# A change to a kernel

A Trainium2 kernel in raw Bass. Each change is traced through the code before it is run; then its result is given, and at the end why.

## The inputs

From the reference program:

~~~python
D_MODEL = 2048
BATCH = 1
SEQ = 256
DEPTH = 2
S5_WIDTH = D_MODEL // 2
S5_GROUP = 16
S5_GROUPS = S5_WIDTH // S5_GROUP
S5_STATE = 64
DA_HEADS = 8
DA_HEAD_DIM = 64
DA_V_DIM = 2 * DA_HEAD_DIM
DA_WIDTH = DA_HEADS * DA_V_DIM
E_IN = 2 * S5_WIDTH + 4 * DA_WIDTH
E_OUT = S5_WIDTH + DA_WIDTH
FOX_HEADS = 16
FOX_HEAD_DIM = D_MODEL // FOX_HEADS
FOX_WIDTH = FOX_HEADS * FOX_HEAD_DIM
O_IN = 4 * FOX_WIDTH + FOX_HEADS
Q_BLOCK = 128
N_EVEN = (DEPTH + 1) // 2
N_ODD = DEPTH // 2
EPS = 1e-6
kernel_name = "hybrid_s5_diffattn_fox_block"
~~~

The reference program's inputs, by name, type and shape:

~~~text
x: float32 [1, 256, 2048]
e_norm: float32 [1, 2048]
e_w_in: float32 [1, 2048, 6144]
e_w_out: float32 [1, 2048, 2048]
s5_lambda_re: float32 [1, 64, 64]
s5_lambda_im: float32 [1, 64, 64]
s5_log_dt: float32 [1, 64]
s5_b_re: float32 [1, 64, 64, 16]
s5_b_im: float32 [1, 64, 64, 16]
s5_c_re: float32 [1, 64, 16, 64]
s5_c_im: float32 [1, 64, 16, 64]
s5_d: float32 [1, 1024]
s5_w_glu: float32 [1, 1024, 1024]
s5_b_glu: float32 [1, 1024]
da_q_norm: float32 [1, 128]
da_k_norm: float32 [1, 128]
da_lambda_q1: float32 [1, 64]
da_lambda_k1: float32 [1, 64]
da_lambda_q2: float32 [1, 64]
da_lambda_k2: float32 [1, 64]
da_out_norm: float32 [1, 128]
o_norm: float32 [1, 2048]
o_w_in: float32 [1, 2048, 8208]
o_b_f: float32 [1, 16]
o_w_out: float32 [1, 2048, 2048]
fox_q_norm: float32 [1, 128]
fox_k_norm: float32 [1, 128]
~~~

## The kernel

This version passes the check below. Parts that the changes do not touch are left out, as marked.

~~~python
from contextlib import ExitStack
import math
import numpy as np
import concourse.bass as bass
from concourse import mybir
F32 = mybir.dt.float32
F32R = mybir.dt.float32r
I32 = mybir.dt.int32
ALU = mybir.AluOpType
ACT = mybir.ActivationFunctionType
AX = mybir.AxisListType
P = 128
# ... lines 13 to 15 left out
KT = D // P
CW = 512
UK = 2
UNITS = KT // UK
RING = 4
# ... lines 21 to 23 left out
GP = 32
HOP = 4
NCH = T // HOP
TB = 8
TH = TB // 2
DA_PAIRS = 4
# ... lines 30 to 43 left out
CH_Z = CH_DA + 2 * DA_PAIRS
# ... lines 45 to 50 left out
FREE_Z = FREE_DA + DA_PAIRS
# ... lines 52 to 88 left out
class Count:
    def __init__(self, sem):
        self.sem, self.base, self.local, self.it, self.per = sem, 0, 0, None, 0
    def enter(self, it, per):
        self.it, self.per, self.local = it, per, 0
# ... lines 94 to 96 left out
        self.it, self.local = None, 0
    def inc(self, ins):
        ins.then_inc(self.sem, 1)
# ... lines 100 to 106 left out
def build(nc, d, out_dram):
    ctx = ExitStack()
    with ctx:
        def sb(name, shape, dt=F32):
            return ctx.enter_context(nc.sbuf_tensor(name, shape, dt))
        def sem(name):
            return ctx.enter_context(nc.semaphore(name))
# ... lines 114 to 118 left out
        with nc.sbuf_tensor("early", [P, 4, CT * T], F32) as early:
# ... lines 120 to 123 left out
        uz = sb("uz", [P, KT, T])
# ... lines 125 to 217 left out
        b_n = carve("scr", 2, GP, 16)
        c_n = carve("scr", 2, CT, 2 * 64).rearrange("p r a (g n) -> p r a g n", g=2)
        prm = [carve("scr", GP) for _ in range(20)]
        iot = carve("scr", 5 * P)
        junk = uz[:, 0:CT, :].rearrange("p a t -> p (a t)")
        assert used["scr"] <= main0
        used["scr"] = main0
        flat = carve("scr", main1 - main0)
        tab_t = [x.rearrange("p r n -> p (r n)").rearrange("p (i c) -> p i c", i=TB) for x in prod]
        bt = [flat[:, 4096 + 512 * k:4608 + 512 * k].rearrange("p (a h) -> p a h", a=GP) for k in range(2)]
        ca_t = flat[:, 3072:3456].rearrange("p (i k h) -> p i k h", i=TB, k=HOP - 1)
        cc = [flat[:, at:at + 512].rearrange("p (i k h) -> p i k h", i=TB, k=HOP) for at in (3840, 4480)]
        b_f, p_f = (x.rearrange("p r n -> p (r n)").rearrange("p (i f n) -> p i f n", i=TB, f=2) for x in (b_t, p_of))
        st_b = flat[:, 0:1024].rearrange("p (x f n) -> p x f n", x=2 * DA_PAIRS, f=2)
        st_p = flat[:, 1024:1280].rearrange("p (g r n) -> p g r n", g=2, r=2)
        prod_f = [x.rearrange("p r n -> p (r n)").rearrange("p (i n) -> p i n", i=TB) for x in prod]
        made = [prod_f[0], p_f[:, :, 0, :]]
        phc = carve("scr", 4, GP + 2)
        with nc.sbuf_tensor("mg", [P, TB, NCH], F32) as mg:
            pass
        wf2 = sb("wf2", [P, KT, 32], F32R)
        phr = sb("phr", [P, GP], F32R)
        ph_hi, ph_lo, mag_all, ph_all = (phc[:, k, 0:GP] for k in range(4))
        fox = uz.rearrange("p k t -> p (k t)").rearrange("p (c t n) -> p c t n", c=4, t=NT)
        q_f, k_f, v_f, z_f = (fox[:, c] for c in range(4))
        keep = res.rearrange("p t n -> p (t n)")
        ca = keep[:, 0:2048].rearrange("p (r i k h) -> p r i (k h)", r=2, i=TB, k=HOP)
        near = keep[:, 2048:3072].rearrange("p (i n) -> p i n", i=TB)
        b0 = keep[:, 3072:3584].rearrange("p (r i h) -> p r i h", r=2, i=TB)
        pw = keep[:, 3584:3904].rearrange("p (r k i) -> p r k i", r=2, k=5)
        sin_t, u4, cos_t = (early[:, k, :].rearrange("p (i c) -> p i c", i=GP) for k in (0, 2, 3))
        bc_all = early[:, 1, :].rearrange("p (b f n) -> p b f n", b=DA_PAIRS, f=4)
        bank = [ctx.enter_context(nc.psum_tensor(f"bank{i}", [P, CW], F32)) for i in range(8)]
        acc = [bank[0:2], bank[2:4]]
        trb, scb, xb, yb = bank[4], bank[5], bank[6], bank[7]
        out0_acc = [[xb, yb], acc[1], acc[0], acc[1]]
        raw_in = [sem(f"raw_in{i}") for i in range(RING)]
        raw_half, hi_half, lo_half, first_half = (sem(n) for n in ("raw_half", "hi_half", "lo_half", "first_half"))
        hi_done = sem("hi_done")
        lo_done = sem("lo_done")
        unit_used = sem("unit_used")
        acc_free = [sem("acc_free0"), sem("acc_free1")]
        x_in = [sem(f"x_in{k}") for k in range(UNITS)]
        rows_in, par_in, bc_in, s5_in, wf_in, res_in = (sem(n) for n in
            ("rows_in", "par_in", "bc_in", "s5_in", "wf_in", "res_in"))
        out_done = sem("out_done")
        pool_const, tile_ps, tile_hi, tile_lo = (sem(n) for n in
            ("pool_const", "tile_ps", "tile_hi", "tile_lo"))
        ssq_done, r_done, diag_done, rbc_ps, rbc_done = (sem(n) for n in
            ("ssq_done", "r_done", "diag_done", "rbc_ps", "rbc_done"))
        prm_rows, prm_ps, prm_ld, prm_exp, prm_ang, prm_trig = (sem(n) for n in
            ("prm_rows", "prm_ps", "prm_ld", "prm_exp", "prm_ang", "prm_trig"))
# ... lines 270 to 276 stand in the diff
            ("c_in", "bp_ps", "bp_sb", "p_out", "b_out", "bt_in", "made_done"))
        xin_sb, near_ps, near_sb, x_ps, x_read, h_done, y_ps = (sem(n) for n in
            ("xin_sb", "near_ps", "near_sb", "x_ps", "x_read", "h_done", "y_ps"))
        b0_done, hold_done = sem("b0_done"), sem("hold_done")
        gelu_done, s5_hi, s5_lo, v_out = sem("gelu_done"), sem("s5_hi"), sem("s5_lo"), sem("v_out")
        bias_in = sem("bias_in")
        qk_sq, qk_ss, qk_rn, qk_ready = sem("qk_sq"), sem("qk_ss"), sem("qk_rn"), sem("qk_ready")
        qkt_ps, qkt_sb, sc_ps, sc_max, p_exp, p_ready, pt_ps, pt_sb = (sem(n) for n in
            ("qkt_ps", "qkt_sb", "sc_ps", "sc_max", "p_exp", "p_ready", "pt_ps", "pt_sb"))
        pv_ps, pv_ssq, pv_rn, y_ready, yt_ps, yt_hi, yt_lo = (sem(n) for n in
            ("pv_ps", "pv_ssq", "pv_rn", "y_ready", "yt_ps", "yt_hi", "yt_lo"))
        rows_out, decay_done, fox_cq = (sem(n) for n in ("rows_out", "decay_done", "fox_cq"))
        decay_in = [sem(f"decay_in{k}") for k in range(FOX_GROUPS)]
        b_rows = nc.dram_tensor("b_rows", (TB, 16, 2 * DA_PAIRS, 2 * 64), F32).ap()
        p_rows = nc.dram_tensor("p_rows", (HOP, GP, 2, 2 * 64), F32).ap()
        decay_rows = nc.dram_tensor("decay_rows", (FOX_GROUPS * FOX_HEADS, T), F32).ap()
        glu_half = sem("glu_half")
        glu_sig, glu_y0, glu_y, glu_hi, glu_lo, silu_done = (sem(n) for n in
            ("glu_sig", "glu_y0", "glu_y", "glu_hi", "glu_lo", "silu_done"))
        x1_done, x1_kept, x1_ps, x1_hi, x1_lo, x1_ssq, r2_done, r2_sum = (sem(n) for n in
            ("x1_done", "x1_kept", "x1_ps", "x1_hi", "x1_lo", "x1_ssq", "r2_done", "r2_sum"))
        f_sbuf, f_tps = sem("f_sbuf"), sem("f_tps")
        wf_hi, wf_lo, f_ps, f_z, f_abs, f_exp1, f_ln, f_ls, c_ps, c_done = (sem(n) for n in
            ("wf_hi", "wf_lo", "f_ps", "f_z", "f_abs", "f_exp1", "f_ln", "f_ls", "c_ps", "c_done"))
        dve_link, act_link, pool_link = (Count(sem(n)) for n in ("dve_link", "act_link", "pool_link"))
        lambda_done = sem("lambda_done")
        def head_no(a, h):
            return 2 * a + h
        def score_no(a, k):
            return 4 * a + k
        def fox_no(i, h):
            return FOX_HEADS * i + (2 * DA_PAIRS + h)
        def fox_score(i, h):
            return FOX_HEADS * i + (4 * DA_PAIRS + h)
        def s5_at(n, s, i):
            return s + 2 * UNITS * (n - 1 - i)
        def place(eng, at):
            return at if isinstance(at, int) else eng.snap(at)
        def unit_rows(w, kt0, n=UK):
            return w.rearrange("(k p) n -> p k n", p=P)[:, kt0:kt0 + n, :]
        block = ctx.enter_context(nc.Block())
        @block.sync
        def _(sp):
            def load(c, j, src):
                dst = raw[:, j % RING, :]
                if isinstance(c, int) and (c, j) == (0, 0):
                    sp.dma_start(dst[:, 0:CW], src[:, 0, :]).then_inc(raw_half, 16)
                    sp.dma_start(dst[:, CW:2 * CW], src[:, 1, :]).then_inc(raw_in[0], 32)
                elif len(src.shape) == 3:
                    sp.dma_start(dst.rearrange("p (k n) -> p k n", k=src.shape[1]), src).then_inc(raw_in[j % RING], 32)
                else:
                    dst = dst.rearrange("p (k b n) -> p k b n", k=UK, b=2)
                    for k in range(UK):
                        sp.dma_start(dst[:, k, :, :], src[:, k, :, :]).then_inc(raw_in[j % RING], 16)
            def chunk(c, cols, rot_kt=0):
                for j in range(UNITS):
                    src = cols(j)
# ... lines 334 to 336 left out
                    load(c, j, src)
# ... lines 338 to 347 left out
            def p_load(i, k):
# ... lines 349 to 351 left out
                for g in range(2):
                    src = p_rows[k, TB * i:TB * i + TB, g, :].rearrange("(o i) m -> o i m", o=1)
                    sp.dma_start(p_f[rows_of(k, g)].rearrange("p i f n -> p i (f n)"), src.to_broadcast([16, TB, 2 * 64]))\
                        .then_inc(bt_in, 16)
            def b_load(i, k):
# ... lines 357 to 359 left out
                for g in range(2):
                    src = b_rows[:, :, 2 * i + g, :].rearrange("i h m -> h i m")
                    sp.dma_start(b_f[rows_of(k, g)].rearrange("p i f n -> p i (f n)"), src).then_inc(bt_in, 16)
# ... lines 363 to 391 left out
            steps_of(w_e, 2 * S5W, S5W, CH_DA, DA_PAIRS)
# ... lines 393 to 395 left out
            sp.wait_ge(y_ps, DA_PAIRS)
# ... lines 397 to 414 left out
        def _(pe):
# ... lines 416 to 460 left out
            def chunk_start(pair, free):
                pe.wait_ge(acc_free[pair], free + 1)
# ... lines 463 to 542 left out
            def fox_qk_turn(i, h):
                n = fox_no(i, h)
                if h == 0:
                    pe.wait_ge(qk_ready, 4 * i + (2 * DA_PAIRS + 4))
# ... lines 547 to 570 left out
            def fox_values(i, h):
                pe.wait_ge(pt_sb, fox_no(i, h) + 1)
                pe.wait_ge(y_ready, fox_no(i, h) + 1)
                if h == 0:
                    pe.wait_ge(acc_free[0], 2 * i + (FREE_FOX + 3))
# ... lines 576 to 584 left out
                    mm = nc.tensor.transpose(xb[:, t * P:(t + 1) * P], y_o[:, h % 2, t, :], ident)
                mm.then_inc(yt_ps, 1)
            def fox_early(i, s):
                if s in FOX_QKT:
                    fox_qk_turn(i, FOX_QKT[s])
                if s in FOX_SC:
                    fox_scores(i, FOX_SC[s])
                if s in FOX_PT:
                    fox_p_turn(i, FOX_PT[s])
            def fox_late(i, s, at_pv, at_pt, at_yt):
                if s in at_yt:
                    fox_y_turn(i, at_yt[s])
                if s in at_pv:
                    fox_values(i, at_pv[s])
                if s in at_pt:
                    fox_p_turn(i, at_pt[s])
            def p_rows_turn():
                pe.wait_ge(pw_done, 1)
                for r in range(2):
                    mm = nc.tensor.transpose(scb[:, r * P:(r + 1) * P], pw[:, r, 1:HOP + 1, :].rearrange("p k i -> p (k i)"), ident)
                mm.then_inc(bp_ps, 1)
            def b_rows_turn(half):
                if half == 0:
                    pe.wait_ge(bc_b, 1)
                pe.wait_ge(bc_c, half + 1)
                for b in range(2):
                    for r in range(2):
                        at = (2 * r + b) * P
                        mm = nc.tensor.transpose((trb, scb)[half][:, at:at + P], bc_all[:, 2 * half + b, r, :], ident)
                mm.then_inc(bp_ps, 1)
            def s5_near(i, h):
                if h == 0:
                    if i:
                        pe.wait_ge(gelu_done, i)
                    pe.wait_ge(cc_done, 2 * i + 2)
                    pe.wait_ge(b0_done, i + 1)
                    pe.wait_ge(dd_done, i + 1)
                else:
                    pe.wait_ge(qkt_sb, head_no(i, 1) + 1)
                    if i:
                        pe.wait_ge(x_read, 2 * i)
                o = (xb, yb)[h]
                for e in range(TH):
                    t, at = TH * h + e, e * 64
                    for r in range(2):
                        nc.tensor.matmul(o[0:32, at:at + 64], b0[:, r, t, :],
                                         cc[r][:, t, :, :].rearrange("p k h -> p (k h)"), start=r == 0, stop=False)
                    mm = nc.tensor.matmul(o[0:32, at:at + 16], ident[:, 32 * e:32 * e + 32],
                                          diag_d[:, h, :], start=False, stop=True)
                mm.then_inc(near_ps, 1)
            def s5_in_x(i, h):
                pe.wait_ge(near_sb, 2 * i + (h + 1))
# ... lines 637 to 642 stand in the diff
                    for r in range(2):
                        at = r * (TH * NCH) + e * NCH
                        for c in (slice(0, 64), slice(64, P)):
                            mm = nc.tensor.matmul(o[c, at:at + NCH], xin[:, t, r, c], u4[:, TB * i + t, :],
                                                  start=True, stop=True)
                mm.then_inc(x_ps, 1)
            def tokens_at(h, k, e, first):
                at = (HOP * h + k) * NCH
                return xb[32 * e:32 * e + 32, at + first:at + NCH]
            def s5_out_near(i):
                pe.wait_ge(x_read, 2 * i + 1)
                pe.wait_ge(near_sb, 2 * i + 2)
                for h in range(2):
                    for k in range(HOP):
                        for e in range(TH):
                            t = TH * h + e
                            nc.tensor.matmul(tokens_at(h, k, e, 0), near[:, t, 32 * k:32 * k + 32], u4[:, TB * i + t, :],
                                             start=h == 0 and k == 0, stop=False, skip_group_check=True)
            def s5_out_y(i, h):
                pe.wait_ge(h_done, 2 * i + (h + 1))
                if h == 0:
                    pe.wait_ge(ca_done, i + 1)
                for k in range(HOP):
                    for r in range(2):
                        for e in range(TH):
                            mm = nc.tensor.matmul(tokens_at(h, k, e, 1), ca[:, r, TH * h + e, 32 * k:32 * k + 32],
                                                  hst[h][:, r, e * NCH:(e + 1) * NCH - 1], start=False, stop=r == 1,
                                                  skip_group_check=True)
                if h:
                    mm.then_inc(y_ps, 1)
            def beside(n, s, heads):
                s5(n, s)
                for a, at in heads:
                    attention(a, at)
            def s5(n, s):
                for i in range(DA_PAIRS):
                    at = s5_at(n, s, i)
                    for h in range(2):
                        if NEAR_SLOT[h] == at:
                            s5_near(i, h)
                    for h in range(2):
                        if X_SLOT[h] == at:
                            s5_in_x(i, h)
                    if YN_SLOT == at:
                        s5_out_near(i)
                    for h in range(2):
                        if Y_SLOT[h] == at:
                            s5_out_y(i, h)
            pe.wait_ge(pool_const, 1)
            pe.wait_ge(rows_in, 16)
            nc.tensor.transpose(xb[:, 0:16], rows_e, ident[0:16, 0:16]).then_inc(prm_ps, 1)
            def tiles(b):
# ... lines 695 to 712 left out
            def c_turn(k):
                if k == 0:
                    pe.wait_ge(c_twice, 1)
# ... lines 716 to 757 left out
            for i in range(DA_PAIRS):
                step(i, i == 0)
            for c in range(2):
                chunk_start(c, FREE_Z)
                for j in range(UNITS):
                    cols_unit(CH_Z + c, j, (xh, xl), lambda a: UK * j + a, acc[c], UK, CW)
                    beside(DA_PAIRS, c * UNITS + j, [(DA_PAIRS - 1, c * UNITS + j)])
            glu_banks = [acc[0][0], acc[0][1], acc[1][0], acc[1][1]]
            pe.wait_ge(s5_lo, DA_PAIRS)
# ... lines 767 to 769 left out
            def x1_turn(n):
                pe.wait_ge(x1_done, 2 * (n + 1))
                if n == 0:
                    pe.wait_ge(yt_lo, 2 * DA_PAIRS + 1)
# ... lines 774 to 783 left out
            for n in range(4):
# ... lines 785 to 788 left out
                for j in range(UNITS):
                    if n == 0 and j == 0:
                        pe.wait_ge(yt_lo, 2 * DA_PAIRS + 1)
# ... lines 792 to 864 left out
                c, j = c + 1, j - UNITS
            act.wait_ge(raw_in[j % RING], c * 64 + (32 * (j // RING) + 32))
            act.wait_ge(unit_used, c * UNITS + (j - RING + 2)) if not (isinstance(c, int) and c * UNITS + j < RING) else None
            nc.scalar.activation(wh[:, j % RING, :], raw[:, j % RING, :], ACT.Copy).then_inc(hi_done, 1)
        def split_lo(dve, c, j):
            if j >= UNITS:
                c, j = c + 1, j - UNITS
            dve.wait_ge(hi_done, c * UNITS + (j + 1))
            nc.vector.tensor_tensor(wl[:, j % RING, :], raw[:, j % RING, :],
                                    wh[:, j % RING, :].bitcast(F32), ALU.subtract).then_inc(lo_done, 1)
        @block.scalar
        def _(act):
            link = act_link.inc
            def bc(src, n):
                return src.rearrange("(a n) -> a n", a=1).to_broadcast([P, n])
            act.dma_start(rows_e, d["e_norm"][0].rearrange("(a n) -> a n", n=P)).then_inc(rows_in, 16)
            small = [(rows[at:at + n, :], d[name][0].rearrange("(a n) -> a n", n=P), par_in) for at, name, n in
                     ((0, "o_norm", 16), (16, "s5_d", 8), (24, "s5_b_glu", 8), (32, "da_q_norm", 1),
                      (33, "da_k_norm", 1), (34, "fox_q_norm", 1), (35, "fox_k_norm", 1), (36, "da_out_norm", 1))]
            small += [(lamr_r, d["s5_lambda_re"][0].rearrange("(a b) p -> a (b p)", b=2), par_in),
                      (lami_r, d["s5_lambda_im"][0].rearrange("(a b) p -> a (b p)", b=2), par_in),
                      (ldt_in, d["s5_log_dt"][0].rearrange("(a b) -> a b", b=2), par_in),
                      (bf, bc(d["o_b_f"][0], 16), par_in)]
            matrices = [(b_n[:, at, :, :], d[name][0].rearrange("(a b) p h -> (b p) a h", b=2), s5_in)
                      for at, name in ((0, "s5_b_re"), (1, "s5_b_im"))]
            small += [(lamv[:, k, :], bc(d[name][0], 64), bc_in) for k, name in
                      enumerate(("da_lambda_q1", "da_lambda_k1", "da_lambda_q2", "da_lambda_k2"))]
            matrices += [(c_n[:, at, :, 0, :], d[name][0].rearrange("(a b) h p -> (b h) a p", b=8), c_in)
                      for at, name in ((0, "s5_c_re"), (1, "s5_c_im"))]
            def tiles_up(b):
                act.wait_ge(tile_ps, b + 1)
                for e in range(2):
                    kt = 2 * b + e
                    nc.scalar.activation(xh[:, kt, :], bank[4 + b % 2][:, e * T:(e + 1) * T],
                                         ACT.Copy, scale=e_col[:, kt:kt + 1]).then_inc(tile_hi, 1)
            def squares(t):
                nc.scalar.activation(junk, res[:, t, :], ACT.Square, accum_out=ssq[:, t:t + 1]).then_inc(ssq_done, 1)
                act.wait_ge(ssq_done, t + 1)
            act.wait_ge(prm_ps, 1)
            nc.scalar.activation(e_col, xb[:, 0:16], ACT.Copy).then_inc(prm_ld, 1)
            act.wait_ge(prm_ld, 1)
            tiles_up(0)
            act.wait_ge(raw_half, 16)
            nc.scalar.activation(wh[:, 0, 0:CW], raw[:, 0, 0:CW], ACT.Copy).then_inc(hi_half, 1)
            act.wait_ge(raw_in[0], 32)
            nc.scalar.activation(wh[:, 0, CW:2 * CW], raw[:, 0, CW:2 * CW], ACT.Copy).then_inc(hi_done, 1)
            tiles_up(1)
            for j in range(1, LEAD):
                split_hi(act, 0, j)
            def chunk_tokens(half, k):
                act.wait_ge(acc_free[half], 2)
                s, q = k // 4, k % 4
# ... lines 917 to 923 stand in the diff
                for g in range(2):
                    at = slice(64 * g, 64 * g + 64)
                    src = bank[4 + k][at, :].rearrange("p (b i g h) -> p b i g h", b=2, g=2, h=16)[:, :, :, g, :]
                    dst = bc_all[at, 2 * (k % 2):2 * (k % 2) + 2, 2 + k // 2, :].rearrange("p b (i h) -> p b i h", h=16)
                    ins = nc.scalar.activation(dst, src, ACT.Copy, scale=1.0 if k < 2 else -1.0)
                ins.then_inc(bc_c, 1)
            def table(k):
                half = slice(TB * k, TB * k + TB)
                act.wait_ge(tab_ang, k + 1)
                nc.scalar.activation(cos_t[:, half, :], sin_t[:, half, :], ACT.Abs).then_inc(tab_abs, 1)
                nc.scalar.activation(sin_t[:, half, :], sin_t[:, half, :], ACT.Sin, scale=SIN_SCALE)
                act.wait_ge(tab_abs, k + 1)
                nc.scalar.activation(cos_t[:, half, :], cos_t[:, half, :], ACT.Sin, scale=-SIN_SCALE, bias=half_pi)\
                    .then_inc(tab_done, 1)
            def rows_out_of(k):
                act.wait_ge(bp_ps, k + 1)
                if k == 0:
                    nc.scalar.activation(st_p, scb[:, 0:2 * P].rearrange("p (r g n) -> p g r n", r=2, g=2), ACT.Copy).then_inc(bp_sb, 1)
                else:
                    nc.scalar.activation(st_b[:, 4 * k - 4:4 * k, :, :].rearrange("p x f n -> p f x n"),
                                         (trb, scb)[k - 1][:, :].rearrange("p (f x n) -> p f x n", f=2, x=4), ACT.Copy).then_inc(bp_sb, 1)
            def s5_spread(i, r):
                act.wait_ge(made_done, 2 * i + (r + 1))
                if r == 0:
                    act.wait_ge(x_ps, 2 * i)
                    act.wait_ge(group_done, 1)
                for g in range(2):
                    ins = nc.scalar.activation(xin[:, :, r, 64 * g:64 * g + 64], made[r],
                                               ACT.Copy, scale=of_group[:, g:g + 1])
                ins.then_inc(xin_sb, 1)
            def s5_near(i, h):
                act.wait_ge(near_ps, 2 * i + (h + 1))
                if h == 0:
                    act.wait_ge(y_ps, i) if i else act.wait_ge(zeros, 1)
                    act.wait_ge(group_done, 1)
                src = (xb, yb)[h][0:32, 0:256].rearrange("p (i k c) -> p i k c", i=TH, k=HOP)
                for s in range(HOP):
                    dst = near[32 * s:32 * s + 32, TH * h:TH * h + TH, :].rearrange("p i (k g c) -> p i k g c", k=HOP, g=2)
                    for g in range(2):
                        ins = nc.scalar.activation(dst[:, :, HOP - 1 - s:HOP, g, :], src[:, :, 0:s + 1, :], ACT.Copy,
                                                   scale=of_group[0:32, g:g + 1])
                ins.then_inc(near_sb, 1)
            def s5_own(i):
                if i:
                    act.wait_ge(y_ps, i)
                    act.wait_ge(near_ps, 2 * i)
                else:
                    act.wait_ge(zeros, 1)
                    act.wait_ge(bc_b, 1)
                    act.wait_ge(bc_c, 4)
                for r in range(2):
                    nc.scalar.activation(cc[r][:, :, 0, :], bc_all[:, i, 2 + r, :].rearrange("p (i h) -> p i h", h=16), ACT.Copy)
# ... lines 976 to 985 left out
            def s5_pad(i, r):
# ... lines 987 to 990 left out
                for g in range(2):
                    at = slice(64 * g, 64 * g + 64)
                    dst = ca[at, r, :, :].rearrange("p i (k h) -> p (i k) h", k=HOP)[:, :, 16 * g:16 * g + 16]
                    ins = nc.scalar.activation(dst, cc[r][at].rearrange("p i k h -> p (i k) h"), ACT.Copy)
                if r:
                    ins.then_inc(ca_done, 1)
            def s5_gelu(i):
                act.wait_ge(y_ps, i + 1)
                src = xb[:, :].rearrange("p (k s c) -> p k s c", k=2, s=HOP)
                dst = uz[:, 2 * i:2 * i + 2, :].rearrange("p k (c s) -> p k s c", s=HOP)
                nc.scalar.activation(dst, src, ACT.Gelu_apprx_tanh).then_inc(gelu_done, 1)
            def s5_high(i):
                act.wait_ge(gelu_done, i + 1)
                nc.scalar.activation(yh[:, 2 * i:2 * i + 2, :], uz[:, 2 * i:2 * i + 2, :], ACT.Copy).then_inc(s5_hi, 1)
            def s5(n, s):
                for i in range(DA_PAIRS):
                    at = s5_at(n, s, i)
                    if TABLE_SLOT == at:
                        table(i)
                    if OWN_SLOT == at:
                        s5_own(i)
                    if HOLD_SLOT == at:
                        s5_hold(i)
                    for r in range(2):
                        if SPREAD_SLOT[r] == at:
                            s5_spread(i, r)
                    for h in range(2):
                        if PAD_SLOT[h] == at:
                            s5_pad(i, h)
                        if NEAR_SLOT[h] + 1 == at:
                            s5_near(i, h)
                    if GELU_SLOT == at:
                        s5_gelu(i)
                    if HIGH_SLOT == at:
                        s5_high(i)
            def params(c, j):
                if (c, j) == (1, 3):
                    act.wait_ge(prm_ps, 2)
                    nc.scalar.activation(colp[:, 16:53], xb[:, 160:197], ACT.Copy).then_inc(prm_ld, 1)
                if (c, j) == (1, 5):
                    act.wait_ge(prm_ang, 1)
                    nc.scalar.activation(prm[3], prm[2], ACT.Exp).then_inc(prm_exp, 1)
                if (c, j) == (1, 6):
                    act.wait_ge(prm_ang, 2)
                    nc.scalar.activation(mag_all, prm[4], ACT.Exp, scale=float(HOP))
                    nc.scalar.activation(prm[9], prm[4], ACT.Exp).then_inc(prm_exp, 1)
                    act.wait_ge(lambda_done, 1)
                    nc.scalar.activation(lt[:, 2:4], lt[:, 0:2], ACT.Exp).then_inc(prm_exp, 1)
                    act.wait_ge(prm_ang, 3)
                    nc.scalar.activation(prm[11], prm[10], ACT.Sin, scale=SIN_SCALE).then_inc(prm_trig, 1)
                    nc.scalar.activation(prm[13], prm[10], ACT.Abs).then_inc(prm_trig, 1)
                    act.wait_ge(prm_trig, 2)
                    nc.scalar.activation(prm[12], prm[13], ACT.Sin, scale=-SIN_SCALE, bias=half_pi).then_inc(prm_trig, 1)
            for c in range(2):
                for j in range(UNITS):
                    if c == 0 and j + TLEAD < UNITS:
                        tiles_up(j + TLEAD)
                    split_hi(act, c, j + LEAD)
                    if c == 0:
                        for dst, src, arrived in small[2 * j:2 * j + 2]:
                            act.dma_start(dst, src).then_inc(arrived, 16)
                        if 5 <= j < 5 + NT:
                            squares(j - 5)
                    else:
                        if j % 2 == 0:
                            dst, src, arrived = matrices[j // 2]
                            act.dma_start(dst, src).then_inc(arrived, 16)
                        params(c, j)
                        if j >= 3:
# ... lines 1060 to 1066 stand in the diff
                if s - 1 in B_TURN:
                    rows_out_of(s - B_TURN[0])
                if 4 <= s < 8:
                    c_out(s - 4)
            def gate():
                act.wait_ge(acc_free[1], FREE_FOX + 1)
                nc.scalar.activation(uz[:, CT:2 * CT, :], uz[:, CT:2 * CT, :], ACT.Silu).then_inc(silu_done, 1)
            def qk_out(i):
                act.wait_ge(unit_used, i * (2 * UNITS) + (UNITS * (CH_DA + 1) + 1))
                if not (isinstance(i, int) and i == 0):
                    act.wait_ge(qkt_ps, i * 2)
                nc.scalar.activation(qk[:, 0, :], acc[0][0][:, :], ACT.Copy, scale=r_tok[:, 0:1])
                nc.scalar.activation(qk[:, 1, :], acc[0][1][:, :], ACT.Copy, scale=r_tok[:, 1:2]).then_inc(acc_free[0], 1)
            def qk_square(i, t):
                first = isinstance(i, int) and i == 0
                act.wait_ge(acc_free[0], i + (FREE_DA + 2))
                if t or not first:
                    act.wait_ge(qk_ss, i * NT + t)
                if t == 0 and not first:
                    act.wait_ge(p_ready, i * 2)
                nc.scalar.activation(s_sb[:, 1:4:2, 0:T], qk[:, t, :].rearrange("p (a b) -> p a b", a=2), ACT.Square)\
                    .then_inc(qk_sq, 1)
            def v_out_of(i):
                act.wait_ge(unit_used, i * (2 * UNITS) + (UNITS * (CH_DA + 2) + 1))
                if not (isinstance(i, int) and i == 0):
                    act.wait_ge(y_ready, i * 2 + 1)
                for t in range(NT):
                    ins = nc.scalar.activation(vz[:, t, 0:T], acc[1][t][:, 0:T], ACT.Copy, scale=r_tok[:, t:t + 1])
                ins.then_inc(v_out, 1)
            def z_out(i):
                act.wait_ge(v_out, i + 1)
                for t in range(NT):
                    ins = nc.scalar.activation(vz[:, t, T:2 * T], acc[1][t][:, T:2 * T], ACT.Silu, scale=r_tok[:, t:t + 1])
                ins.then_inc(acc_free[1], 1)
            def qkt_out(a, h):
                act.wait_ge(qkt_ps, head_no(a, h) + 1)
                o = (trb, yb)[h]
                nc.scalar.activation(qkt[:, h, 0, :], o[:, 0:T], ACT.Copy, scale=g_qk[0][:, 0:1])
                nc.scalar.activation(qkt[:, h, 1, :], o[:, T:2 * T], ACT.Copy, scale=g_qk[0][:, 1:2]).then_inc(qkt_sb, 1)
            def far_bias(a, h):
                if h == 0:
                    act.wait_ge(qk_ss, NT * (a + 1))
                    if a:
                        act.wait_ge(pt_ps, head_no(a, 0))
                nc.scalar.activation(s_sb[:, 2 * h:2 * h + 2, :],
                                     dist.rearrange("p (c n) -> p c n", c=1).to_broadcast([P, 2, 3 * P]), ACT.Copy,
                                     scale=2.0 ** -(head_no(a, h) + 1)).then_inc(bias_in, 1)
            def exps(a, k):
                act.wait_ge(sc_max, score_no(a, k) + 1)
                for t, o, w in ((0, T, P), (1, 0, T)):
                    ins = nc.scalar.activation(s_sb[:, k, o:o + w], s_sb[:, k, o:o + w], ACT.Exp, scale=-1.0,
                                               bias=nmax[:, 2 * k + t:2 * k + t + 1],
# ... lines 1119 to 1173 left out
            def fox_out(i, c):
# ... lines 1175 to 1187 left out
                ins.then_inc(acc_free[c % 2], 1)
            def fox_square(i, b, t):
                if t == 0:
                    act.wait_ge(acc_free[b], 2 * i + (FREE_FOX + 2))
                act.wait_ge(qk_ss, 4 * i + (2 * DA_PAIRS + 2 * b + t - 1))
# ... lines 1193 to 1247 left out
            act.wait_ge(slopes, 2)
            for i in range(DA_PAIRS):
                step(i, i == 0, setup if i == 0 else None)
            for s in range(2 * UNITS):
                s5(DA_PAIRS, s)
                attention(DA_PAIRS - 1, s)
# ... lines 1254 to 1258 left out
            def glu_up(n):
                act.wait_ge(glu_y, n + 1)
                nc.scalar.activation(yh[:, n, :], uz[:, n, :], ACT.Copy).then_inc(glu_hi, 1)
# ... lines 1262 to 1346 left out
        def _(dve):
            def link(ins):
                dve_link.inc(ins)
                dve.wait_ge(dve_link.sem, dve_link.value())
# ... lines 1351 to 1354 left out
            for k, first in enumerate((yt_lo, y_ready, acc_free[0], acc_free[1], unit_used)):
                v.memset(junk1[:, k:k + 1], 0.0).then_inc(first, 1)
            v.memset(expo, -0.5).then_inc(slopes, 1)
# ... lines 1358 to 1365 left out
            for half, done, then in ((0, hi_half, lo_half), (1, hi_done, lo_done)):
                at = slice(half * CW, (half + 1) * CW)
# ... lines 1368 to 1442 left out
            def b_blocks(f):
# ... lines 1444 to 1451 left out
                link(v.tensor_tensor(bc_all[:, :, f, :], *(x.rearrange("p (b i) h -> p b (i h)", b=DA_PAIRS) for x in bt), op))
                if f:
                    v.memset(junk1[:, 0:1], 0.0).then_inc(bc_b, 1)
            def gains():
# ... lines 1456 to 1462 left out
                v.tensor_scalar(g_dao, g_dao, 1.0 - LAMBDA_INIT, None, ALU.mult).then_inc(slopes, 1)
# ... lines 1464 to 1488 left out
            def s5_far(i, r):
# ... lines 1490 to 1495 left out
                def times(o, f, k):
                    x = bc_all[:, i, 2 + f, :].rearrange("p (i k h) -> p i k h", k=1, h=16).to_broadcast([P, TB, HOP - 1, 16])
                    y = pw[:, k, 1:HOP, a_].rearrange("p k (i h) -> p i k h", h=1).to_broadcast([P, TB, HOP - 1, 16])
                    return v.tensor_tensor(o, x, y, ALU.mult)
                o = cc[r][:, :, 1:HOP, :]
# ... lines 1501 to 1558 left out
            def s5_low(i):
                dve.wait_ge(s5_hi, i + 1)
                at = slice(2 * i, 2 * i + 2)
                v.tensor_tensor(yl[:, at, :], uz[:, at, :], yh[:, at, :].bitcast(F32), ALU.subtract).then_inc(s5_lo, 1)
            def s5(n, s):
                for i in range(DA_PAIRS):
# ... lines 1565 to 1570 left out
            def s5_ahead(n, s):
                for i in range(DA_PAIRS):
# ... lines 1573 to 1582 left out
                if n == DA_PAIRS and s in LOW_SLOT:
# ... lines 1584 to 1587 left out
            def cols_out(c, at):
                dve.wait_ge(unit_used, UNITS * (c + 1) + 1)
                for half in range(2):
                    o = acc[c % 2][half][:, :].rearrange("p (a t) -> p a t", a=2)
                    ins = v.tensor_tensor(uz[:, at + 2 * half:at + 2 * half + 2, :], o,
                                          rbc.rearrange("p (a t) -> p a t", a=1).to_broadcast([P, 2, T]), ALU.mult)
                ins.then_inc(acc_free[c % 2], 1)
# ... lines 1595 to 1641 left out
            def head_out(a, h):
                dve.wait_ge(pv_rn, head_no(a, h) + 1)
                if h == 0:
                    dve.wait_ge(acc_free[1], a + (FREE_DA + 2))
# ... lines 1646 to 1687 left out
            def fox_squares(i, b, t):
                m = 4 * (2 * b + t)
                dve.wait_ge(qk_sq, 4 * i + (2 * DA_PAIRS + 2 * b + t + 1))
# ... lines 1691 to 1709 left out
            def fox_head_out(i, h):
                dve.wait_ge(pv_ps, fox_no(i, h) + 1)
                dve.wait_ge(yt_ps, fox_no(i, h) - 1)
                if h == 0:
                    dve.wait_ge(acc_free[1], 2 * i + (FREE_FOX + 3))
# ... lines 1715 to 1738 left out
            for i in range(DA_PAIRS):
                step(i, i == 0)
            for s in range(2 * UNITS):
                s5(DA_PAIRS, s)
                attention(DA_PAIRS - 1, s)
                split_lo(dve, CH_Z + s // UNITS, s % UNITS + LEAD)
                s5_ahead(DA_PAIRS, s)
# ... lines 1746 to 1749 left out
            def glu_mul(n):
# ... lines 1751 to 1753 left out
                v.tensor_tensor(glu_s[:, n, :], glu_s[:, n, :], uz[:, CT + n, :], ALU.mult).then_inc(glu_y0, 1)
                dve.wait_ge(glu_y0, n + 1)
                v.tensor_tensor(uz[:, n, :], uz[:, n, :], glu_s[:, n, :], ALU.mult).then_inc(glu_y, 1)
            def glu_low(n):
                dve.wait_ge(glu_hi, n + 1)
                v.tensor_tensor(yl[:, n, :], uz[:, n, :], yh[:, n, :].bitcast(F32), ALU.subtract).then_inc(glu_lo, 1)
# ... lines 1760 to 1845 left out
        def _(pool):
            g = nc.gpsimd
            def link(ins):
                pool_link.inc(ins)
                pool.wait_ge(pool_link.sem, pool_link.value())
# ... lines 1851 to 1855 left out
            link(g.iota(iot[:, 0:NCH].bitcast(I32), pattern=[[HOP, NCH]], base=0, channel_multiplier=0))
            g.tensor_copy(steps, iot[:, 0:NCH].bitcast(I32)).then_inc(steps_done, 1)
            link(g.memset(later, 1.0))
            link(g.memset(later[:, 0:1], 0.0))
            link(g.iota(iot[:, T:2 * T].bitcast(I32), pattern=[[-1, T]], base=P, channel_multiplier=1))
            link(g.iota(iot[:, 2 * T:2 * T + P].bitcast(I32), pattern=[[-1, P]], base=0, channel_multiplier=1))
            link(g.tensor_copy(dist, iot[:, T:2 * T + P].bitcast(I32)))
            link(g.memset(mask, 0.0))
            link(g.memset(upto, 1.0))
            for o, w, base in ((0, T, P), (T, P, 0)):
                for m, fill in ((dist, FAR), (mask, -FAR)):
                    link(g.affine_select(out=m[:, o:o + w], in_=m[:, o:o + w], compare_op=ALU.is_ge, fill=fill,
                                         base=base, pattern=[[-1, w]], channel_multiplier=1))
            g.affine_select(out=upto, in_=upto, compare_op=ALU.is_ge, fill=0.0,
                            base=0, pattern=[[1, P]], channel_multiplier=-1).then_inc(pool_const, 1)
            pool.wait_ge(ssq_done, 2)
            pool.wait_ge(slopes, 1)
            link(g.tensor_scalar(ssq, ssq, 1.0 / D, EPS, ALU.mult, ALU.add))
            g.tensor_tensor(r_tok, ssq, expo[:, 0:2], ALU.pow).then_inc(r_done, 1)
            def qk_norm(i, t):
                n = CW // 64
                pool.wait_ge(qk_ss, i * NT + (t + 1))
                at = slice(t * n, (t + 1) * n)
                g.tensor_tensor(rnn[:, at], ssn[:, at], expo[:, at], ALU.pow).then_inc(qk_rn, 1)
            def fox_norm(i, b, t):
                m = 4 * (2 * b + t)
                pool.wait_ge(qk_ss, 4 * i + (2 * DA_PAIRS + 2 * b + t + 1))
                link(g.tensor_tensor(rnn[:, m:m + 4], ssn[:, m:m + 4], expo[:, m:m + 4], ALU.pow))
                x = (q_f, k_f)[b][:, t, :].rearrange("p (s e) -> p s e", e=HD)
                rn = rnn[:, m:m + 4].rearrange("p (s e) -> p s e", e=1)
                g.tensor_tensor(x, x, rn.to_broadcast([P, 4, HD]), ALU.mult).then_inc(qk_ready, 1)
            def out_norm(a, h):
                pool.wait_ge(p_exp, score_no(a, 2 * h) + 1)
                l, x = lsum[:, 4 * h:4 * h + 2], rno[:, 2 * h:2 * h + 2]
                if a:
                    pool.wait_ge(y_ready, head_no(a - 1, h) + 2)
                link(g.tensor_tensor(x, l, eps, ALU.mult))
                link(g.tensor_tensor(x, x, l, ALU.mult))
                pool.wait_ge(pv_ssq, head_no(a, h) + 1)
                link(g.tensor_tensor(sso[:, 2 * h:2 * h + 2], sso[:, 2 * h:2 * h + 2], x, ALU.add))
                g.tensor_tensor(rno[:, 2 * h:2 * h + 2], sso[:, 2 * h:2 * h + 2], expo[:, 0:2], ALU.pow).then_inc(pv_rn, 1)
            def step(i):
                if i:
                    out_norm(i - 1, 0)
                if i < DA_PAIRS:
                    qk_norm(i, 0)
                if i:
                    out_norm(i - 1, 1)
                if i < DA_PAIRS:
                    qk_norm(i, 1)
            g.memset(keep[:, 0:3584], 0.0).then_inc(zeros, 1)
            pool.wait_ge(c_in, 16 * 2)
# ... lines 1908 to 1913 stand in the diff
                pool.wait_ge(x1_done, 2 * (n + 1))
                for t in range(NT):
                    ins = g.tensor_copy(res[:, t, n * CW:(n + 1) * CW], x1_st[n % 2][:, t, :])
                ins.then_inc(x1_kept, 1)
            pool.wait_ge(r2_sum, 1)
            link(g.tensor_scalar(ssr, ssr, 1.0 / D, EPS, ALU.mult, ALU.add))
            g.tensor_tensor(r2_tok, ssr, expo[:, 0:2], ALU.pow).then_inc(r2_done, 1)
            def fox_decay(n):
                pool.wait_ge(decay_in[n // FOX_HEADS], 16)
                g.tensor_tensor(decay[:, n, T:T + P], decay[:, n, 0:P], mask[:, T:T + P], ALU.add)
                g.tensor_tensor(decay[:, n, P:T], decay[:, n, P:T], mask[:, P:T], ALU.add).then_inc(decay_done, 1)
            for b in range(2):
                for t in range(NT):
                    fox_norm(0, b, t)
            for n in range(FOX_GROUPS * FOX_HEADS):
                fox_decay(n)
            with pool.Fori(1, FOX_GROUPS) as i:
                pool_link.enter(i - 1, FOX_POOL_LINKS)
                for b in range(2):
                    for t in range(NT):
                        fox_norm(i, b, t)
            pool_link.leave(FOX_GROUPS - 1)
_INS = ["x", "e_norm", "e_w_in", "e_w_out", "s5_lambda_re", "s5_lambda_im", "s5_log_dt", "s5_b_re", "s5_b_im",
        "s5_c_re", "s5_c_im", "s5_d", "s5_w_glu", "s5_b_glu", "da_q_norm", "da_k_norm", "da_lambda_q1",
        "da_lambda_k1", "da_lambda_q2", "da_lambda_k2", "da_out_norm", "o_norm", "o_w_in", "o_b_f", "o_w_out",
        "fox_q_norm", "fox_k_norm"]
def kernel(**inputs):
    import numpy as _np
    import concourse.bacc as _bacc
    from concourse import mybir as _mybir
    from concourse.bass_utils import run_bass_kernel_spmd as _run
    nc = _bacc.Bacc("TRN2", target_bir_lowering=False, num_devices=1)
    arrays, args = {}, {}
    for name in _INS:
        a = _np.ascontiguousarray(inputs[name])
        arrays[f"in_{name}"] = a
        args[name] = nc.dram_tensor(f"in_{name}", a.shape, _mybir.dt.from_np(a.dtype), kind="ExternalInput").ap()
    out = nc.dram_tensor("out_dram", (1, T, D), F32, kind="ExternalOutput").ap()
    build(nc, args, out)
    r = _run(nc, [arrays], core_ids=[0])
    return r.results[0]["out_dram"]
~~~

## The check

Each version is built for the chip and then run in the instruction-level simulator with its race detector on. The run must end, and the outputs must be finite and agree with the reference within bounds. A version can fail by a data race, a semaphore race, a deadlock, NaN or inf, wrong values, a read of memory that it has not written, or a refusal by the build. The simulator fills memory that was never written with NaN and refuses most reads of bytes that still belong to an earlier tile. The race detector takes semaphore waits and drains, with what follows from them, as order. Queue order serves between TensorE's matmuls and transposes, except in the row-tile case below; on another engine it does not order a compute instruction's write after an earlier compute instruction's read, whatever the distance. It also counts as data races, when nothing orders them, two engines on one PSUM bank and 32-partition quadrant, reads included; two matmuls from different row tiles of one tiling mode into one bank and quadrant; and two Pool instructions in which different Q7 cores both read or both write the same 16 partitions, the cores being counted from each operand's start partition. A wait on an engine's compute instruction covers its earlier compute instructions. Most reads of SBUF or PSUM bytes last written under another tensor's name are refused, padding included.

## Change 1, to the kernel above

~~~diff
--- before.py
+++ after.py
@@ -270,7 +270,7 @@
         c_twice, c_ps_in, bc_b, bc_c, pw_done, zeros = (sem(n) for n in
             ("c_twice", "c_ps_in", "bc_b", "bc_c", "pw_done", "zeros"))
         tab_ang, tab_abs, tab_done = (sem(n) for n in ("tab_ang", "tab_abs", "tab_done"))
-        u4_done, slopes = sem("u4_done"), sem("slopes")
+        u4_done, u4_late, slopes = sem("u4_done"), sem("u4_late"), sem("slopes")
         cc_done, ca_done, dd_done, steps_done, group_done = (sem(n) for n in
             ("cc_done", "ca_done", "dd_done", "steps_done", "group_done"))
         c_in, bp_ps, bp_sb, p_out, b_out, bt_in, made_done = (sem(n) for n in
@@ -637,6 +637,8 @@
                 if h == 0:
                     pe.wait_ge(xin_sb, 2 * i + 2)
                     pe.wait_ge(u4_done, i // 2 + 1)
+                    if i >= DA_PAIRS // 2:
+                        pe.wait_ge(u4_late, 1)
                 o = (xb, yb)[h]
                 for e in range(TH):
                     t = TH * h + e
@@ -917,7 +919,7 @@
                 src = uz[32 * q:32 * q + 32, 4 * half:4 * half + 4, :].rearrange("p k (c s) -> p k c s", s=HOP)
                 dst = u4[32 * s:32 * s + 32, 16 * half:16 * half + 16, :].rearrange("p (k q) c -> p k q c", q=4)
                 ins = nc.scalar.activation(dst[:, :, q, :], src[:, :, :, HOP - 1 - s], ACT.Copy)
-                if k == 15:
+                if k == (15, 5)[half]:
                     ins.then_inc(u4_done, 1)
             def c_out(k):
                 act.wait_ge(c_ps_in, k + 1)
@@ -1060,7 +1062,7 @@
                             for k in (2 * j - 6, 2 * j - 5):
                                 chunk_tokens(k // 16, k % 16)
             def setup(s):
-                for k in (10 + 2 * s, 11 + 2 * s) if s < 6 else (16 + s,):
+                for k in (10 + 2 * s, 11 + 2 * s) if s < 6 else ():
                     chunk_tokens(k // 16, k % 16)
                 if s == 3:
                     rows_out_of(0)
@@ -1908,6 +1910,18 @@
             for r in range(2):
                 ins = g.tensor_copy(c_n[:, r, :, 1, :], c_n[:, r, :, 0, :])
             ins.then_inc(c_twice, 1)
+            pool.wait_ge(c_twice, 1)
+            pool.wait_ge(acc_free[1], 2)
+            for k in range(6, 16):
+                s, q = k // 4, k % 4
+                src = uz[32 * q:32 * q + 32, 4:8, :].rearrange("p k (c s) -> p k c s", s=HOP)[:, :, :, HOP - 1 - s]
+                dst = u4[32 * s:32 * s + 32, 16:32, :].rearrange("p (k q) c -> p k q c", q=4)[:, :, q, :]
+                ins = g.tensor_copy(dst, src)
+                if k == 15:
+                    ins.then_inc(u4_late, 1)
+                    pool.wait_ge(u4_late, 1)
+                else:
+                    link(ins)
             for i in range(DA_PAIRS + 1):
                 step(i)
             for n in range(4):
~~~

### Trace

1. Diff hunks in order.
 - New semaphore `u4_late`.
 - PE `s5_in_x(i, 0)` gains `pe.wait_ge(u4_late, 1)` for i >= 2.
 - ACT `chunk_tokens` increments `u4_done` at k == 15 for half 0 and at k == 5 for half 1.
 - ACT `setup(s)` issues no chunk for s >= 6.
 - Pool, after `c_twice`, waits for `c_twice` and `acc_free[1]` at 2. It then copies k = 6..15 from `uz[.., 4:8, :]` to `u4[.., 16:32, :]`, nine with `link` and the last with `u4_late`.

2. Is every chunk still copied exactly once? The main ACT loop at c = 1 issues (2j-6, 2j-5): j = 3 gives 0, 1 and j = 7 gives 8, 9. `setup(0)` gives 10, 11; `setup(2)` gives 14, 15; `setup(3)` gives 16, 17, which is half 1 k 0, 1; `setup(5)` gives 20, 21, which is half 1 k 4, 5. The old s = 6..15 gave 22..31, half 1 k 6..15. Pool's `range(6, 16)` is that same set of ten.

3. Do the Pool patterns name the same elements? Trip k = 6: s = 1, q = 2, source partitions 64..95, `uz[:, 4:8, :]` viewed as k = 4, c = 64, s = 4 at index 2, shape [32, 4, 64]. The destination is partitions 32..63, `u4` rows 16..31 split into k = 4, q = 4 at q = 2, shape [32, 4, 64]. Trip k = 10: s = 2, q = 2, source 64..95 at token index 1, destination 64..95. Trip k = 15: s = 3, q = 3, source 96..127 at token index 0, destination 96..127. These equal the ACT expressions with half = 1. Values are F32 in and out, so a copy keeps them.

4. Are the operands legal on Pool? Both lie in SBUF (`uz`, and `u4` from `early`), and `tensor_copy` is among Pool's common operations in the Trainium skill's GPSIMD Engine Reference. No PSUM operand appears. The loop names k, s, q, src, dst do not shadow `g`, `link`, `uz` or `u4`.

5. Could Pool read `uz` kt 4..7 before it is written? `acc_free[1]` gets 1 from the DVE memset in the `enumerate` loop and its next increment from `cols_out(1, ..)`, attached to the second of its two multiplications. ACT used this same threshold for these same bytes: `act.wait_ge(acc_free[half], 2)`. The wait covers DVE's earlier multiplication too. Later increments from ACT come after further chunks, whose `chunk_start` waits for the bank to be freed, so the second increment is unambiguous. The call line for `cols_out` is left out; the ACT consumer fixes its meaning.

6. Can an unordered overwrite hit `uz` kt 4..7 during the Pool reads? `squares` writes `junk` (kt 0..7), but at c = 0, j = 5 and 6, before chunk 1 is evacuated there. `s5_gelu(0)` writes kt 0..1 and `s5_gelu(1)` kt 2..3. `s5_gelu(2)` writes kt 4..5 after `y_ps` reaches 3. That increment belongs to a PE matmul issued after `s5_in_x(2, 0)`, hence after PE's wait on `u4_late`. The chain Pool read, `u4_late`, PE, `y_ps`, ACT write is complete. The z chunks go to kt 8 and up, where `gate` and `glu_mul` find them.

7. Do ACT and Pool writes to `u4` overlap? ACT half 1 covers partitions 0..31 with q 0..3, and partitions 32..63 with q 0, 1. Pool begins at partitions 32..63, q 2. The interleaved 256-byte rows are disjoint. Half 0 lies in rows 0..15, Pool's in rows 16..31.

8. Who reads `u4`? `s5_in_x` and `s5_out_near`, both with index `TB * i + t`. For i = 0, 1 the rows are 0..15, covered by `u4_done` >= 1 (half 0, k = 15). For i = 2, 3 the rows are 16..31: `u4_done` >= 2 comes from half 1, k = 5 and covers ACT's six copies, and `u4_late` >= 1 covers Pool's ten. Head 1 has no wait of its own but follows head 0 in PE's stream, as does `s5_out_near`, which also waits for `x_read`. No other printed line reads `u4`. Any other waiter on `u4_done` would be in omitted lines.

9. Are the Pool instructions safe against each other? The Trainium skill's GPSIMD Engine Reference says consecutive Pool instructions are not a barrier between Q7 cores. The copies begin at partitions 0, 32, 64 or 96, so core 0 serves a different 16-partition block in successive copies, and full-width instructions divide differently again. k = 6 reads from partition 64 and k = 7 from 96; both write at 32. Before k = 6 stands `pool.wait_ge(c_twice, 1)`, which covers the `c_n` copies and the earlier memset of `keep`. Between copies, `link` waits on completion. After k = 15 stands `pool.wait_ge(u4_late, 1)`, so `qk_norm(0, 0)` starts behind it. Every neighbour pair has a completion wait.

10. Does `link` disturb the later counts? Nine more increments occur before `pool_link.enter(i - 1, FOX_POOL_LINKS)`, outside the loop, like the many links in Pool's setup. The per-trip number is unchanged because the loop body is. `value()` is left out, but it already serves static links of any number there.

11. Can Pool's new wait close a cycle? `acc_free[1]` = 2 needs PE to finish chunk 1 and DVE to scale it with `rbc`, which needs `r_done`. Pool issued `r_done`, `pool_const`, `zeros` and `c_twice` already. Pool's next duty is `qk_norm(0, 0)`, needed only for the first attention chunk, which follows chunk 1. PE's `u4_late` wait needs only Pool's copies. No cycle appears.

12. Semaphore budget: the declared set is about 138 with the new one, below the 256 on the core, of which some are reserved. `u4_late` has one increment by one engine, so its waits have one meaning. No buffer grows.

13. Weighing: no fault was found in coverage, order, counts or legality. The riskiest access is Pool's read of `uz` kt 4..7 against ACT's `s5_gelu(2)`, closed by `pe.wait_ge(u4_late, 1)` ahead of the matmuls behind `y_ps`. The remaining doubt rests in omitted lines that might use the `u4` bytes or `u4_done` otherwise. The forecast is that the version passes.

Verdict before the run: it passes the check (chance of passing: 90 in 100).

### Result

The version passed the check. It also gave the right result on a Trainium2 chip.

## Why change 1 passed

A near version failed with a data race:

~~~text
RaceCondition: Serialization hazard (Pool instruction with Q7 core 0 reading SBUF partitions 96-111 then Pool instruction with Q7 core 6 reading SBUF partitions 96-111): the earlier instruction is Pool instruction #38 and engine Pool is only synchronized with Pool instructions through #37 when the current instruction issues; two Q7 cores both reading, or both writing, the same 16 SBUF partitions at the same time can corrupt data and hang the Pool engine (seen on trn2 hardware). Make the Pool engine wait for the earlier instruction's completion before it issues the current one.
Earlier instruction:
[cut]
~~~

From that version to this one:

~~~diff
--- before.py
+++ after.py
@@ -1920,4 +1920,5 @@
                 if k == 15:
                     ins.then_inc(u4_late, 1)
+                    pool.wait_ge(u4_late, 1)
                 else:
                     link(ins)
~~~

The new Pool copies could most easily break on the Q7 core split. The message states the rule: two Pool instructions in which different cores both read, or both write, the same 16 partitions need a completion wait between them. The setup counts cores from each operand's start partition.

At k = 15, s and q are both 3, so `src` is `uz[96:128, 4:8, :]` and core 0 reads partitions 96-111. After the loop comes `step(0)`, whose first compute instruction is the `pow` of `qk_norm(0, 0)`. It reads `ssn[:, at]`, apparently at full width, so core 6 reads 96-111. Its own `pool.wait_ge(qk_ss, i * NT + (t + 1))` does not wait for the copy.

Here `pool.wait_ge(u4_late, 1)` follows the k = 15 copy and closes the pair. In the near version only that line is missing. The message gives exactly this overlap: Pool instruction #38 with core 0 on 96-111, then core 6 on 96-111, with Pool synchronized only through #37. The message does not name the copies; that #38 is the k = 15 copy and the later one is `qk_norm(0, 0)` is likely. The nine earlier copies are each closed by `link(ins)`.

For the data, `pe.wait_ge(u4_late, 1)` holds back the matmuls for i = 2 and 3, and so the later `s5_gelu(2)` write over Pool's source.

The trace in hindsight. The forecast was right. Step 9 decided it: it found the start-partition core shift and named the wait after k = 15 that keeps `qk_norm(0, 0)` behind the copy, the line the near version lacks. Step 12's 138 recounts with four `decay_in` semaphores, though `FOX_GROUPS` and some early lines are left out. Step 5 rested on the left-out call of `cols_out`, step 6 on left-out slot constants, and step 10 on the left-out `value()`. The pass settles, for the simulator, the doubt about unseen users of `u4` or `u4_done`; the right result on a Trainium2 chip shows it for that run.

To carry over. When partition-sliced copies move to Pool, check every pair of Pool instructions, neighbours or not, including the last copy against the next full-width Pool instruction, for a completion wait or an explicit drain between them wherever different Q7 cores, counted from each operand's start, both read or both write the same 16 partitions.
